# Final RMSNorm tail of the last layer: broadcast of the inverse norm and the order and engines of the output scaling

A Trainium2 kernel in Tile, reviewed for correctness before it was run.

## The reference

~~~python
import math
import jax, jax.numpy as jnp
from jax import lax
import numpy as np
D_MODEL = 1024
BATCH = 1
SEQ = 1024
DEPTH = 2
N_META = 16
CHUNK = 64
N_PAD = (-N_META) % CHUNK
DN_HEADS = 4
DN_HEAD_DIM = 128
DN_WIDTH = DN_HEADS * DN_HEAD_DIM
SC_GROUPS = 4
SC_WIDTH = D_MODEL - DN_WIDTH
MIX_WIDTH = DN_WIDTH + SC_WIDTH
DN_CONV = 3
SC_CONV = 3
D_FF = ((-(-8 * D_MODEL // 3) + 255) // 256) * 256
RMS_EPS = 1e-6
L2_EPS = 1e-6
IN_SIZES = (3 * DN_WIDTH, DN_WIDTH, 2 * DN_HEADS, 2 * DN_HEADS, SC_WIDTH, SC_WIDTH, SC_WIDTH)
IN_WIDTH = 4 * DN_WIDTH + 4 * DN_HEADS + 3 * SC_WIDTH
kernel_name = "hymba_gdn_shortconv_encoder"
def rmsnorm(x, w):
    xf = x.astype(jnp.float32)
    y = xf * lax.rsqrt(jnp.mean(xf * xf, axis=-1, keepdims=True) + RMS_EPS)
    return (y * w.astype(jnp.float32)).astype(x.dtype)
def l2norm(x):
    xf = x.astype(jnp.float32)
    return xf * lax.rsqrt(jnp.sum(xf * xf, axis=-1, keepdims=True) + L2_EPS)
def depthwise_conv_centred(x, w):
    K, C = w.shape
    return lax.conv_general_dilated(
        x, w.astype(x.dtype)[:, None, :], window_strides=(1,),
        padding=[(K // 2, K // 2)], dimension_numbers=('NWC', 'WIO', 'NWC'),
        feature_group_count=C)
def chunk_gated_delta_rule(q, k, v, g, beta):
    Bsz, T, H, Dk = q.shape
    Dv = v.shape[-1]
    N = T // CHUNK
    def to_chunks(t):
        return jnp.swapaxes(t.reshape((Bsz, N, CHUNK) + t.shape[2:]), 2, 3)
    q = to_chunks(q) * (Dk ** -0.5)
    k = to_chunks(k)
    v = to_chunks(v)
    g = to_chunks(g)
    beta = to_chunks(beta)
    G = jnp.cumsum(g, axis=-1)
    incl = jnp.tril(jnp.ones((CHUNK, CHUNK), dtype=bool))
    strict = jnp.tril(jnp.ones((CHUNK, CHUNK), dtype=bool), -1)
    decay_mat = jnp.exp(jnp.where(incl, G[..., :, None] - G[..., None, :], -jnp.inf))
    kb = k * beta[..., None]
    vb = v * beta[..., None]
    M = jnp.where(strict, jnp.einsum('bnhid,bnhjd->bnhij', kb, k) * decay_mat, 0.0)
    A = M + jnp.eye(CHUNK, dtype=M.dtype)
    u = lax.linalg.triangular_solve(A, vb, left_side=True, lower=True, unit_diagonal=True)
    w = lax.linalg.triangular_solve(A, kb * jnp.exp(G)[..., None], left_side=True, lower=True,
                                    unit_diagonal=True)
    attn = jnp.einsum('bnhid,bnhjd->bnhij', q, k) * decay_mat
    q_dec = q * jnp.exp(G)[..., None]
    k_dec = k * jnp.exp(G[..., -1:] - G)[..., None]
    g_last = jnp.exp(G[..., -1])
    def step(S, inp):
        u_c, w_c, qd_c, kd_c, a_c, gl_c = inp
        v_new = u_c - jnp.einsum('bhcd,bhde->bhce', w_c, S)
        o = jnp.einsum('bhcd,bhde->bhce', qd_c, S) + jnp.einsum('bhij,bhje->bhie', a_c, v_new)
        S = S * gl_c[..., None, None] + jnp.einsum('bhcd,bhce->bhde', kd_c, v_new)
        return S, o
    S0 = jnp.zeros((Bsz, H, Dk, Dv), jnp.float32)
    xs = tuple(jnp.moveaxis(t, 1, 0) for t in (u, w, q_dec, k_dec, attn, g_last))
    _, o = lax.scan(step, S0, xs)
    o = jnp.transpose(o, (1, 0, 3, 2, 4))
    return o.reshape(Bsz, T, H, Dv)
def hybrid_mixer(h, w_in, conv_qkv_w, a_log, dt_bias, dn_norm_w, sc_conv_w, w_out):
    Bsz, L, _ = h.shape
    proj = h @ w_in.astype(h.dtype)
    idx = list(np.cumsum(IN_SIZES)[:-1])
    qkv, z, b_raw, a_raw, sc_b, sc_c, sc_h = jnp.split(proj, idx, axis=-1)
    qkv = jax.nn.silu(depthwise_conv_centred(qkv, conv_qkv_w))
    q, k, v = jnp.split(qkv, 3, axis=-1)
    q = l2norm(q.reshape(Bsz, L, DN_HEADS, DN_HEAD_DIM))
    k = l2norm(k.reshape(Bsz, L, DN_HEADS, DN_HEAD_DIM))
    v = v.reshape(Bsz, L, DN_HEADS, DN_HEAD_DIM).astype(jnp.float32)
    beta = jax.nn.sigmoid(b_raw.astype(jnp.float32)).reshape(Bsz, L, 2, DN_HEADS)
    g = -jnp.exp(a_log.astype(jnp.float32)) * jax.nn.softplus(
        a_raw.astype(jnp.float32).reshape(Bsz, L, 2, DN_HEADS) + dt_bias.astype(jnp.float32))
    def lpad(t):
        return jnp.pad(t, ((0, 0), (N_PAD, 0)) + ((0, 0),) * (t.ndim - 2))
    def flip(t):
        return jnp.flip(t, axis=1)
    qp, kp, vp, gp, bp = lpad(q), lpad(k), lpad(v), lpad(g), lpad(beta)
    o_fwd = chunk_gated_delta_rule(qp, kp, vp, gp[:, :, 0], bp[:, :, 0])
    o_bwd = flip(chunk_gated_delta_rule(flip(qp), flip(kp), flip(vp),
                                        flip(gp[:, :, 1]), flip(bp[:, :, 1])))
    o = (o_fwd + o_bwd)[:, N_PAD:]
    o = o * lax.rsqrt(jnp.mean(o * o, axis=-1, keepdims=True) + RMS_EPS)
    zf = z.astype(jnp.float32).reshape(Bsz, L, DN_HEADS, DN_HEAD_DIM)
    o = (o * dn_norm_w.astype(jnp.float32) * jax.nn.silu(zf)).reshape(Bsz, L, DN_WIDTH)
    o = o.astype(h.dtype)
    y_sc = sc_b * depthwise_conv_centred(sc_c * sc_h, sc_conv_w)
    mix = jnp.concatenate([o, y_sc], axis=-1)
    return mix @ w_out.astype(h.dtype)
def swiglu(h, w_gate_up, w_down):
    gate, up = jnp.split(h @ w_gate_up.astype(h.dtype), 2, axis=-1)
    return (jax.nn.silu(gate) * up) @ w_down.astype(h.dtype)
def setup_inputs(seed: int = 0) -> dict:
    key = jax.random.key(seed)
    ks = jax.random.split(key, 16)
    f32 = jnp.float32
    x = jax.random.normal(ks[0], (BATCH, SEQ, D_MODEL), f32)
    meta_tokens = jax.random.normal(ks[1], (N_META, D_MODEL), f32)
    norm1_w = 1.0 + 0.01 * jax.random.normal(ks[2], (DEPTH, D_MODEL), f32)
    w_in = jax.random.normal(ks[3], (DEPTH, D_MODEL, IN_WIDTH), f32) * D_MODEL ** -0.5
    conv_qkv_w = jax.random.normal(ks[4], (DEPTH, DN_CONV, 3 * DN_WIDTH), f32) * DN_CONV ** -0.5
    a_log = jnp.log(jax.random.uniform(ks[5], (DEPTH, 2, DN_HEADS), f32, minval=1.0, maxval=16.0))
    dt = jnp.exp(jax.random.uniform(ks[6], (DEPTH, 2, DN_HEADS), f32,
                                    minval=math.log(1e-3), maxval=math.log(1e-1)))
    dt_bias = dt + jnp.log(-jnp.expm1(-dt))
    dn_norm_w = 1.0 + 0.01 * jax.random.normal(ks[7], (DEPTH, DN_HEAD_DIM), f32)
    sc_conv_w = jax.random.normal(ks[8], (DEPTH, SC_CONV, SC_WIDTH), f32) * SC_CONV ** -0.5
    w_out = jax.random.normal(ks[9], (DEPTH, MIX_WIDTH, D_MODEL), f32) * MIX_WIDTH ** -0.5
    norm2_w = 1.0 + 0.01 * jax.random.normal(ks[10], (DEPTH, D_MODEL), f32)
    w_gate_up = jax.random.normal(ks[11], (DEPTH, D_MODEL, 2 * D_FF), f32) * D_MODEL ** -0.5
    w_down = jax.random.normal(ks[12], (DEPTH, D_FF, D_MODEL), f32) * D_FF ** -0.5
    final_norm_w = 1.0 + 0.01 * jax.random.normal(ks[13], (D_MODEL,), f32)
    return {"x": x, "meta_tokens": meta_tokens, "norm1_w": norm1_w, "w_in": w_in,
            "conv_qkv_w": conv_qkv_w, "a_log": a_log, "dt_bias": dt_bias,
            "dn_norm_w": dn_norm_w, "sc_conv_w": sc_conv_w, "w_out": w_out,
            "norm2_w": norm2_w, "w_gate_up": w_gate_up, "w_down": w_down,
            "final_norm_w": final_norm_w}
def reference(x, meta_tokens, norm1_w, w_in, conv_qkv_w, a_log, dt_bias, dn_norm_w,
              sc_conv_w, w_out, norm2_w, w_gate_up, w_down, final_norm_w):
    Bsz = x.shape[0]
    meta = jnp.broadcast_to(meta_tokens.astype(x.dtype)[None], (Bsz, N_META, D_MODEL))
    h = jnp.concatenate([meta, x], axis=1)
    for l in range(DEPTH):
        h = h + hybrid_mixer(rmsnorm(h, norm1_w[l]), w_in[l], conv_qkv_w[l], a_log[l],
                             dt_bias[l], dn_norm_w[l], sc_conv_w[l], w_out[l])
        h = h + swiglu(rmsnorm(h, norm2_w[l]), w_gate_up[l], w_down[l])
    h = rmsnorm(h, final_norm_w)
    return h[:, N_META:]
_drawn_inputs = setup_inputs
def setup_inputs(seed=0):
    import zlib
    import numpy as np
    out = dict(_drawn_inputs(seed))
    spreads = {}
    factors = {'meta_tokens': 2.865,
     'norm1_w': 3.116,
     'dn_norm_w': 8.0,
     'norm2_w': 6.153,
     'final_norm_w': 5.486}
    for name, (base, spread) in spreads.items():
        noise = np.random.default_rng([zlib.crc32(name.encode()), seed]).standard_normal(out[name].shape)
        drawn = base * np.exp(spread * noise) if base else spread * noise
        out[name] = __import__('jax').numpy.asarray(drawn.astype(out[name].dtype))
    for name, factor in factors.items():
        out[name] = (out[name] * factor).astype(out[name].dtype)
    return out
~~~

## The kernel before

This version passed the check below.

Parts that the change does not touch are left out, as marked.

~~~python
from contextlib import ExitStack
import concourse.bass as bass
import concourse.tile as tile
from concourse import mybir
from concourse._compat import with_exitstack
F32 = mybir.dt.float32
F32R = mybir.dt.float32r
BF16 = mybir.dt.bfloat16
AF = mybir.ActivationFunctionType
ALU = mybir.AluOpType
DEPTH = 2
D = 1024
KT = 8
NMETA = 16
L = 1040
H = 4
HD = 128
FT = 22
EPS = 1e-6
WK = 4
BIG = 1e30
C_ID, C_UT, C_LT, C_NF, C_NB, C_SEL, C_SEL2, C_MISC = 0, 128, 256, 384, 512, 640, 656, 672
C_W = 673
P_L = 65
P_N1, P_N2, P_CV, P_SC, P_DN = 0, 8, 16, 52, 64
P_W = 2 * P_L + 8
FULL = [(0, 348), (348, 694), (694, 1040)]
TAIL = [(16, 528), (528, 1040)]
FIN = [(16, 528), (528, 784), (784, 1040)]
NF = 4
NP = (FT - NF) // 2
@with_exitstack
def trunk(ctx: ExitStack, tc: tile.TileContext, xT, w_in, w_ba, w_out, w_gu, w_dn,
          par_d, alog_d, dtb_d, cst_d, eye_d, out):
    nc = tc.nc
    sb = ctx.enter_context(tc.tile_pool(name="sb", bufs=1))
    wp = ctx.enter_context(tc.tile_pool(name="wp", bufs=3))
    dram = ctx.enter_context(tc.tile_pool(name="dram", bufs=1, space=bass.MemoryType.DRAM))
    psp = ctx.enter_context(tc.tile_pool(name="psp", bufs=2, space=bass.MemoryType.PSUM))
# ... lines 40 to 43 left out
    def big(tag, dt=F32):
        return sb.tile([128, 4, L], dt, tag=tag, name=nm(tag))
    def row(tag, dt=F32, bufs=1):
        return sb.tile([128, L], dt, tag=tag, bufs=bufs, name=nm(tag))
    def t2k(tag):
        return sb.tile([128, 4, 128], F32, tag="ck2", bufs=5, name=nm(tag))
    def c4k(tag="c"):
        return sb.tile([128, L], F32, tag="c", bufs=2, name=nm(tag))
    def bank(tag):
        return psp.tile([128, 512], F32, tag=tag, bufs={"acc": 3, "a": 1, "f": 2, "b": 2}[tag], name=nm("p" + tag))
# ... lines 54 to 62 left out
    def after(ins, prev):
        if prev is not None:
            tc.add_manual_dep(ins.ins, prev.ins.name, dep, reason="order")
# ... lines 66 to 77 left out
    par = sb.tile([128, P_W], F32, name="par")
    dma(par, par_d)
    ones = sb.tile([128, 128], F32, name="ones")
    nc.vector.memset(ones, 1.0)
    epsc = sb.tile([128, 1], F32, name="epsc")
# ... lines 83 to 88 left out
    def wsplit(src, hi, lo, raw=None):
        kk = src.shape[1]
        if raw is None:
            raw = wp.tile([128, WK, 128], F32, tag="raw", bufs=2, name=nm("raw"))
# ... lines 93 to 95 left out
    def wload(src, nk):
        res = []
        step = min(nk, WK)
        for k0 in range(0, nk, step):
            kk = min(step, nk - k0)
            hi = wp.tile([128, WK, 128], F32R, tag="whi", name=nm("whi"))
            lo = wp.tile([128, WK, 128], F32R, tag="wlo", name=nm("wlo"))
# ... lines 103 to 106 left out
    def dense(ws, xs, chunks, evac, pool=None):
        for (n0, n1) in chunks:
            n = n1 - n0
            ps = (pool or pacc)()
            K = len(xs)
# ... lines 112 to 133 left out
    def split_scaled(h, wcol, xh, xl):
        act(out=xh, in_=h, func=AF.Copy, scale=wcol)
        return stt(out=xl, in0=h, scalar=wcol, in1=xh.bitcast(F32), op0=ALU.mult, op1=ALU.subtract)
    def add_sq(h, ss, first, add=nc.vector.tensor_tensor, dve=False, prev=None):
        if first:
            after(act(out=ss, in_=h, func=AF.Square), prev)
# ... lines 140 to 146 left out
    cols = {}
    def finish_rstd(ss, chunks):
        for j, (n0, n1) in enumerate(chunks):
            n = n1 - n0
# ... lines 151 to 153 left out
            nc.vector.reciprocal(out=ss[:, n0:n1], in_=ss[:, n0:n1])
    def finish_bc(ss, n0, n1, dst, ps=None):
        e = (n1 - n0) // 4
        sums = ps is None
# ... lines 158 to 168 left out
    S = [(("a0", "a1", "a2"), "a3"), (("b0", "b1", "b2"), "b3")]
    def new_x(tags):
        (t0, t1, t2), r = tags
        A, B, C = big(t0, F32R), big(t1, F32R), big(t2, F32R)
        R = [row(r, F32R, 3) for _ in range(3)] + [row(r + "f", F32R)]
# ... lines 174 to 213 left out
    def first_sums():
        for i, m in enumerate((0, 4, 1, 5, 2, 6, 3, 7)):
            square(i, m)
        finish_bc(ss, 0, L, dram.tile([4, 260], F32, name=nm("rsd")), fps)
    ident = sb.tile([128, 128], F32, name="ident")
    utri = sb.tile([128, 128], F32, name="utri")
    ltri = sb.tile([128, 128], F32, name="ltri")
    sel = sb.tile([128, 36], F32, name="sel")
    sel2 = sb.tile([128, 16], F32, name="sel2")
    misc = sb.tile([128, 1], F32, name="misc")
# ... lines 224 to 234 left out
    alog = sb.tile([128, 2, 8], F32, name="alog")
    dtb = sb.tile([128, 2, 8], F32, name="dtb")
# ... lines 237 to 239 left out
    for l in range(DEPTH):
        last = l == DEPTH - 1
        X, Y = S[l % 2], S[1 - l % 2]
# ... lines 243 to 265 left out
        szd = dram.tile([4, 128, L], F32, name=nm("szd"))
        yd = dram.tile([4, 128, L], F32, name=nm("yd"))
        vkd = dram.tile([9, 128, 2, 512], F32, name=nm("vkd"))
        aqd = dram.tile([9, 2, 128, 512], F32, name=nm("aqd"))
        gd = dram.tile([72, 128], F32, name=nm("gd"))
        rnd = dram.tile([8, L], F32, name=nm("rnd"))
        od = dram.tile([9, 128, 512], F32, name=nm("od"))
        hd = dram.tile([KT, 128, L], F32, name=nm("hd"))
        m0d = dram.tile([2, 2, 4, 16, 16], F32, name=nm("m0d"))
        rsd = [dram.tile([4, 260], F32, name=nm("rsd")) for _ in range(2)]
        off = sb.tile([128, 2, 128], F32, tag="off", name=nm("off"))
# ... lines 277 to 293 left out
        def gates():
# ... lines 295 to 299 left out
            def small(n):
                return sb.tile([128, 2, 9, 4], F32, tag=n, name=nm(n))
# ... lines 302 to 321 left out
            ts(out=sv[0], in0=sv[0], scalar1=0.0, scalar2=None, op0=ALU.max)
            stt(out=sv[0], in0=sv[3], scalar=2.0, in1=sv[0], op0=ALU.mult, op1=ALU.add)
            nA = scr[:, 600:608]
            act(out=nA, in_=alog[:, l, :], func=AF.Exp)
            ts(out=nA, in0=nA, scalar1=-1.0, scalar2=None, op0=ALU.mult)
            for d in range(2):
                tt(out=g[:, d], in0=sv[0][:, 36 * d:36 * d + 36].rearrange("p (c h) -> p c h", c=9),
                   in1=nA[:, 4 * d:4 * d + 4].unsqueeze(1).to_broadcast([128, 9, 4]), op=ALU.mult)
                ts(out=g[:, d, 0, :], in0=g[:, d, 0, :], scalar1=mask16, scalar2=None, op0=ALU.mult)
# ... lines 331 to 339 left out
            dma(gd, grows)
            tt(out=fl(nGb), in0=fl(negG), in1=sv[0][:, 72:144], op=ALU.subtract)
            act(out=fl(negE), in_=psG[:, 0:72], func=AF.Exp)
            ts(out=fl(negE), in0=fl(negE), scalar1=-1.0, scalar2=None, op0=ALU.mult)
# ... lines 344 to 359 left out
        def k_out(c):
# ... lines 361 to 363 left out
            for h in range(H):
                nc.tensor.transpose(ps[0:n, h * 128:(h + 1) * 128], KTt[:, h, s0:s0 + n], ident)
            kt = t2k("kt")
            act(out=kt[0:n].rearrange("p a b -> p (a b)"), in_=ps[0:n], func=AF.Copy)
            adma(vkd[c, 0:n, 1, :], kt[0:n].rearrange("p a b -> p (a b)"))
        at0 = [sb.tile([16, 4, 16], F32, tag=f"at0{d}", name=nm("at0")) for d in range(2)]
        P0 = [sb.tile([16, 4, 16], F32, tag=f"P0{d}", name=nm("P0")) for d in range(2)]
        dirs0 = [0] if last else [0, 1]
        dtd = dram.tile([9, 2, 128, 512], F32, name=nm("dtd"))
# ... lines 373 to 378 left out
        def chunk_p(c):
            if not Pd:
                Pd.extend(sb.tile([128, 4 * L], F32, tag=f"P{d}", name=nm("P")) for d in range(2))
                Pv.extend(p[:, 0:4096].rearrange("p (q i) -> p q i", i=128) for p in Pd)
                p_ = sb.tile([128, 4 * L], F32, tag=Y[0][2], name=nm("ptm"))
# ... lines 384 to 388 left out
            for d in (dirs0 if c == 0 else (0, 1)):
                gr = ptm[(2 * c + d) % 8]
                adma(gr[0:n, :, 0:n], gd[36 * d + 4 * c:36 * d + 4 * c + 4, 0:n].partition_broadcast(n))
                for h in range(H):
                    stt(out=gr[0:n, h, 0:n], in0=gr[0:n, h, 0:n], scalar=nGb[0:n, d, c, h:h + 1], in1=off[0:n, d, 0:n], op0=ALU.subtract, op1=ALU.add)
                act(out=gr[0:n, :, 0:n], in_=gr[0:n, :, 0:n], func=AF.Exp, scale=-1.0)
                adma(dtd[c, d].rearrange("p (h i) -> p h i", h=4)[0:n, :, 0:n], gr[0:n, :, 0:n])
                dst = P0[d] if c == 0 else Pv[d][:, 4 * c - 4:4 * c, :]
                tt(out=dst, in0=kk[0:n, :, 0:n], in1=gr[0:n, :, 0:n], op=ALU.mult)
                if c == 0:
                    def meta(d=d):
                        mt = t2k("mt").rearrange("p a b -> p (a b)")[0:4].rearrange("p (w a b) -> p w a b", w=2, a=16)
                        Wm, Zm = mt[:, 0], mt[:, 1]
                        Tm = t2k("mt").rearrange("p a b -> p (a b)")[0:4, 0:256].rearrange("p (a b) -> p a b", a=16)
                        dma(m0d[d, 0].rearrange("h j i -> j h i"), P0[d])
                        dma(Wm, m0d[d, 0])
                        dma(Zm, eye_d[0:4, :, :][:, 0:16, 0:16])
                        for s in (range(15, 0, -1) if d == 0 else range(0, 15)):
                            r0, r1, a0, a1 = (0, s, s, 16) if d == 0 else (s + 1, 16, 0, s + 1)
                            sh = [4, r1 - r0, a1 - a0]
                            ptt(out=Tm[:, r0:r1, a0:a1], in0=Wm[:, r0:r1, s:s + 1].to_broadcast(sh), in1=Zm[:, s:s + 1, a0:a1].to_broadcast(sh), op=ALU.mult)
                            ptt(out=Zm[:, r0:r1, a0:a1], in0=Zm[:, r0:r1, a0:a1], in1=Tm[:, r0:r1, a0:a1], op=ALU.subtract)
                        dma(m0d[d, 1], Zm)
                        dma(P0[d], m0d[d, 1].rearrange("h j i -> j h i"))
                    metas.append(meta)
            if c in (0, 5) and metas:
                metas.pop(0)()
        def chunk_a(c):
            n, s0 = span(c)
            qk = bank("b").rearrange("p (h i) -> p h i", h=4)
            low(lambda: [mm(qk[0:n, h, 0:n], KTt[:, h, s0:s0 + n], QT[:, h, s0:s0 + n], start=True, stop=True) for h in range(H)])
            for d in (dirs0 if c == 0 else (0, 1)):
                dt_ = t2k("dt")
                adma(dt_[0:n, :, 0:n], dtd[c, d].rearrange("p (h i) -> p h i", h=4)[0:n, :, 0:n])
                tt(out=at0[d] if c == 0 else dt_, in0=qk[0:n, :, 0:n], in1=dt_[0:n, :, 0:n], op=ALU.mult)
                if c > 0:
                    dma(aqd[c, d], dt_.rearrange("p a b -> p (a b)"))
        B = [slice(32 * b, 32 * b + 32) for b in range(4)]
# ... lines 427 to 429 left out
        def sub_start():
            nonlocal Tm
            tmp0.append(big(Y[0][2]))
            Tm = sb.tile([128, 2, 128], F32, tag="off", name=nm("Tm")).rearrange("p a b -> p (a b)")
# ... lines 434 to 452 left out
        def invert(d):
            P_ = Pv[d]
            W, Xi = subs[d]
            tmp = tmp0[0] if d == 0 else big(Y[0][2])
            XB = tmp[:, 3, 0:1024].rearrange("p (q c) -> p q c", q=32)
            ZB = W.rearrange("p a b -> p (a b)").rearrange("p (q i) -> p q i", q=32)
# ... lines 459 to 463 left out
            QS = tmp[:, 2, 0:1024].rearrange("p (q c) -> p q c", q=32)
# ... lines 465 to 468 left out
            def first():
                for qs in halves:
                    ps = fb(32)
                    low(lambda: [mm(ps[B[s], q - qs.start, :], P_[B[f], q, B[s]], XB[B[f], q, :], start=True, stop=True, skip_group_check=True)
                                 for q in range(qs.start, qs.stop) for (f, s) in pairs])
                    for (f, s) in pairs:
                        act(out=QS[B[s], qs, :], in_=ps[B[s]], func=AF.Copy, scale=-1.0)
            def second_third():
                f0, s0 = pairs[0]
                fo, so = 32 * (f0 % 2), 32 * (s0 % 2)
                for qs in halves:
                    ps = fb(32)
                    def turn(q):
                        for (f, s) in pairs:
                            mm(ps[B[f], q - qs.start, :], QS[B[s], q, :], P_[B[s], q, B[s]], start=True, stop=True, skip_group_check=True)
                        mm(ps[B[s0], q - qs.start, :], P_[B[s0], q, B[s0]], QS[B[s0], q, :], start=True, stop=True, skip_group_check=True)
                    low(lambda: [turn(q) for q in range(qs.start, qs.stop)])
                    for (f, s) in pairs:
                        act(out=P_[B[f], qs, B[s]], in_=ps[B[f]], func=AF.Copy)
# ... lines 488 to 491 left out
            F_, S_ = (slice(0, 64), slice(64, 128)) if d == 0 else (slice(64, 128), slice(0, 64))
            def fourth_fifth(q4, q5):
                ps = fb(64)
                def turn(q):
                    if q4 is not None:
                        mm(ps[S_, q, :], P_[F_, 8 * q4 + q, S_], X64[F_, 8 * q4 + q, :], start=True, stop=True, skip_group_check=True)
                    if q5 is not None:
                        mm(ps[F_, q, :], X64[S_, 8 * q5 + q, :], P_[S_, 8 * q5 + q, S_], start=True, stop=True, skip_group_check=True)
                low(lambda: [turn(q) for q in range(8)])
                if q4 is not None:
                    act(out=X64[S_, 8 * q4:8 * q4 + 8, :], in_=ps[S_], func=AF.Copy, scale=-1.0)
                if q5 is not None:
                    act(out=P_[F_, 8 * q5:8 * q5 + 8, S_], in_=ps[F_], func=AF.Copy)
            return [first, second_third] + [lambda a=a, b=b: fourth_fifth(a, b) for a, b in ((0, None), (1, 0), (2, 1), (3, 2), (None, 3))]
        l2s = {}
        def sums(which, q, sq_):
            if which not in l2s:
                l2s[which] = bank("f")
            for j, (n0, n1) in enumerate([(260 * j, 260 * j + 260) for j in range(4)]):
                mm(l2s[which][32 * j:32 * j + 32, :n1 - n0], sel[:, 3 - q:35 - q], sq_[:, n0:n1], start=(q == 0), stop=(q == 3), skip_group_check=True)
            if q == 3 and which == "k":
                normalise(KTt, l2s["k"], 4)
            elif q == 3:
                query_lengths(l2s["q"])
        def query_lengths(l2):
            r4 = t2k("r4").rearrange("p a b -> p (a b)")[:, 0:260]
            nc.vector.tensor_copy(r4, l2[:, 0:260])
            for h in range(H):
                qdma(rnd[h].rearrange("(a c) -> a c", a=4), r4.rearrange("(a b) c -> a b c", b=32)[:, h, :])
            rows = t2k("rows").rearrange("p a b -> p (a b)")[0:36, 0:128]
            nc.gpsimd.memset(rows, 0.0)
            for h in range(H):
                qdma(rows[9 * h:9 * h + 1, 0:16], rnd[h:h + 1, 0:16])
                qdma(rows[9 * h + 1:9 * h + 9, :], rnd[h, 16:L].rearrange("(c p) -> c p", p=128))
            def turn():
                ps = pa()
                low(lambda: nc.tensor.transpose(ps[:, 0:36], rows, ident[0:36, 0:36]))
                ts(out=g[:, 0].rearrange("p c h -> p h c"), in0=ps[:, 0:36].rearrange("p (h c) -> p h c", h=4), scalar1=HD * EPS, scalar2=HD * EPS * EPS, op0=ALU.mult, op1=ALU.add)
            jobs.append(turn)
        def lengths(which, q, row_, buf):
            act(out=row_, in_=row_, func=AF.Silu)
            act(out=buf, in_=row_, func=AF.Square)
            jobs.append(lambda: sums(which, q, buf))
        seq = (4, 5, 6, 7, 0, 1, 2, 3)
        opened = []
# ... lines 537 to 539 left out
        if l == 0:
            opened = [trow(), trow()]
            ws = [pre.pop(4), pre.pop(5)]
            for n0n1 in FULL:
                for t, w, pool in zip(opened, ws, (None, lambda: bank("f"))):
                    dense(w, x, [n0n1], to_row_late(t), pool)
                    if n0n1[1] == L and pool is None:
                        first_sums()
                        gate_rows()
        for pos, i in enumerate(seq):
# ... lines 550 to 561 left out
            dst = (QT if i < 4 else KTt)[:, hh, :]
            if l == 0 and pos == 0:
                pre[seq[2]] = wload(w_in[l, seq[2]], KT)
            conv(t, dst, P_CV + 3 * i, whi_done[0] if l == 0 and pos == 0 else None)
            if i >= 4:
                lengths("k", hh, dst, t)
            if pos == 2:
                g, negG, nGb, negE, gl, bkd = gates()
            nxt = seq[pos + 1] if pos < 7 else 8
            if nxt not in pre and pos + 1 >= len(opened):
                pre[nxt] = wload(w_in[l, nxt], KT)
            if pos == 3:
                jobs.append(None)
                jobs.extend([lambda c=c: k_out(c) for c in range(9)])
                jobs2.extend([None, None] + [lambda c=c: chunk_p(c) for c in range(9)])
        for hh in range(4):
            lengths("q", hh, QT[:, hh, :], c4k("sq"))
        qs_ = jobs[-4:]
        del jobs[-4:]
        jobs.extend([None, None, None, lambda: [f() for f in qs_]])
        sub_start()
        substitute(0)
# ... lines 584 to 597 left out
        def v_store(i, v, c0):
            ps = pa()
            if c0 == 0:
                low(lambda: nc.tensor.transpose(ps[0:16, 0:128], v[:, 0:16], ident))
                vm = t2k("vm")[0:16, 0, :]
                here = tc.cur_priority
                at_prio(evp[0])
# ... lines 605 to 608 left out
            else:
                vt = v[:, 16 + 128 * (c0 - 1):16 + 128 * (c0 + 3)]
                for c in range(4):
                    low(lambda: nc.tensor.transpose(ps[:, c * 128:(c + 1) * 128], vt[:, 128 * c:128 * c + 128], ident))
                act(out=vt, in_=ps, func=AF.Copy)
                adma(vkd[c0:c0 + 4, :, 0, i * 128:(i + 1) * 128].rearrange("c p e -> p c e"), vt.rearrange("p (c e) -> p c e", c=4))
        ca = [0, 1, 8, 2, 7, 3, 6, 4, 5]
        for i in range(4):
# ... lines 617 to 622 left out
            act(out=v, in_=v, func=AF.Silu)
            jobs.extend([lambda i=i, v=v, c0=c0: v_store(i, v, c0) for c0 in (0, 1, 5)])
        def sc_tile(i):
            t0 = trow()
# ... lines 627 to 645 left out
        for j, q in enumerate((4, 5, 0, 6, 7, 1, 2, 3)):
            lov[0] = j < 2
            if j == 1:
                jobs2.extend([lambda c=c: chunk_a(c) for c in ca])
            if j == 3:
                jobs3.extend(invert(1))
# ... lines 652 to 658 left out
        evp[0] = None
        assert not (jobs or jobs2 or jobs3)
        top = tc.cur_priority
        rec = sb.tile([128, 4 * L], F32, tag=Y[0][2], name=nm("rec"))
        O = QT
        St = [t2k("S") for _ in range(2)]
        qso = [t2k("qs") for _ in range(2)]
        vvs = [c4k("vv") for _ in range(2)]
        bk = [[bank("f"), bank("f")], [bank("b"), bank("b")]]
# ... lines 668 to 673 left out
        def scan_step(d, c, first, final):
# ... lines 675 to 693 left out
            else:
# ... lines 695 to 698 left out
                for h in range(H):
                    stt(out=r[0:n, h, :], in0=ks[0:n, h, :], scalar=negE[0:n, d, c, h:h + 1], in1=V[0:n, h, :], op0=ALU.mult, op1=ALU.add)
            need_o = not (c == 0 and d == 0)
            qs = None
            if need_o and not first:
                qs = qso[d]
                for h in range(H):
# ... lines 706 to 720 left out
            extra = None
            if c == 0 and d == 1:
                vr2 = b0
                for h in range(H):
# ... lines 725 to 727 left out
            if need_o:
                po = b1
                for h in range(H):
                    mm(po[0:n, h, :], As[h], vn[0:n, h, :], start=True, stop=extra is None, skip_group_check=True)
                    if extra is not None:
                        mm(po[0:n, h, :], at0[0][:, h, :], extra[0:n, h, :], start=False, stop=True, skip_group_check=True)
            if not final:
                for h in range(H):
# ... lines 736 to 739 left out
            if need_o:
                pof = po[0:n].rearrange("p h e -> p (h e)")
                if c > 0 and c not in done:
                    done.add(c)
                    if first:
# ... lines 745 to 750 left out
        def finalize(c, n, s0, pof, qs, sz):
# ... lines 752 to 762 left out
            st = sb.tile([128, 4], F32, tag="st", bufs=2, name=nm("st"))
# ... lines 764 to 784 left out
        hb = [big(X[0][0]), big(X[0][1])]
        hr = [hb[m // 4][:, m % 4, :] for m in range(KT)]
        t0 = o0
        yh = big(X[0][2], F32R)
# ... lines 789 to 795 left out
        for j, (n0, n1) in enumerate(chunks):
            for t, (hi, lo) in zip(yt, ys):
                after(act(out=hi[:, n0:n1], in_=t[:, n0:n1], func=AF.Copy), read.get((1, 2)) if j and not last else None)
                tt(out=lo[:, n0:n1], in0=t[:, n0:n1], in1=hi[:, n0:n1].bitcast(F32), op=ALU.subtract)
        def add_h(m, then=None):
# ... lines 801 to 804 left out
            return f
        def next_norm(m, xm, wcol, ss):
            def f(n0, n1):
                split_scaled(hr[m][:, n0:n1], wcol, xm[0][:, n0:n1], xm[1][:, n0:n1])
                add_sq(hr[m][:, n0:n1], ss[:, n0:n1], m == 0)
            return f
        for m in range(KT):
            dma(hr[m][:, t0:L], hsrc[m][:, t0:L])
            dense(wload(w_out[l, m, :, 4:8, :], 4), ys, chunks, add_h(m))
        mmp[0] = None
        oh, ol = (sb.tile([128, 4, L], F32R, tag=f"P{d}", name=nm("o")) for d in range(2))
        E = (L - o0) // 4
        NB = 2 * E
# ... lines 818 to 828 left out
        at_prio(base + 3000000)
        ss = row("rstd")
        def out_part(z, m):
            dense(wload(w_out[l, m, :, 0:4, :], 4), os_, hcut[z], add_h(m), pwide)
            v, sv = half(hr[m][:, o0:L], z), half(ss[:, o0:L], z)
            if m == 0:
                act(out=sv, in_=v, func=AF.Square)
            else:
                sq = c4k("sq")[:, 0:NB].rearrange("p (g e) -> p g e", g=2)
                act(out=sq, in_=v, func=AF.Square)
                tt(out=sv, in0=sv, in1=sq, op=ALU.add)
            for (n0, n1) in hcut[z]:
                dma(hd[m][:, n0:n1], hr[m][:, n0:n1])
# ... lines 842 to 856 left out
        ad = dram.tile([FT, 128, L], F32, name=nm("ad"))
        ring = [None]
        wn = [0]
        def wslot(early=False):
            i = 0 if early else wn[0] % 7
            wn[0] += not early
            if i in (0, 2, 4):
                return tuple(wp.tile([128, WK, 128], F32R, tag=t, name=nm(t)) for t in ("whi", "wlo"))
# ... lines 865 to 879 left out
        CW = E if E * 4 > 1024 else NB
        NJ = NB // CW
        def prod(ps, w, t, j, first, stop=True):
            nk = w[0].shape[1]
            for k in range(nk):
                cs = slice(CW * j, CW * j + CW)
                th, tl = (t[0][k], t[1][k]) if isinstance(t[0], list) else (t[0][:, k, :], t[1][:, k, :])
                mm(ps[:, :CW], w[0][:, k, :], th[:, cs], start=first and k == 0, stop=False, skip_group_check=True)
                mm(ps[:, :CW], w[0][:, k, :], tl[:, cs], start=False, stop=False, skip_group_check=True)
                mm(ps[:, :CW], w[1][:, k, :], th[:, cs], start=False, stop=stop and k == nk - 1, skip_group_check=True)
        def raw4(tag):
            if tag == "raw":
                return wp.tile([128, WK, 128], F32, tag="raw", bufs=2, name=nm("raw"))
            return t2k("rw")
        def part(t, z, j):
            v = half(t[:, o0:L], z)
# ... lines 896 to 901 left out
        NE = 4
        early, bks0 = {}, {}
        def early_part(f, q):
            A = raw4("raw")
# ... lines 906 to 913 left out
        npar = sb.tile([128, 4], F32, tag="npar", name=nm("npar"))
        ts(out=npar, in0=par[:, l * P_L + P_N2:l * P_L + P_N2 + 4], scalar1=-1.0, scalar2=None, op0=ALU.mult)
        X0, X1 = hb
        T = {}
        for m in range(KT):
            out_part(0, m)
            if m > 0:
                if m in (1, 5):
                    T[("B11", "B21")[m // 4]] = t_tile((Y[0][0], X[0][2])[m // 4])
                t_split_w(T[("B11", "B21")[(m - 1) // 4]], m - 1, 0)
        for m in range(KT + 2):
            if m < KT:
                out_part(1, m)
            if m == 0:
# ... lines 928 to 957 left out
        for f, q in ((1, 1), (2, 0), (2, 1), (3, 0), (3, 1)):
            early_part(f, q)
        finish_bc(ss, o0, L, rsd[0])
        SEVEN = ("P5", "P3", "P2", "P1", "P6", "P7", "P4")
        BH = {"P2": (1, 0), "P3": (1, 1), "P1": (0, 0), "P7": (0, 0), "P4": (1, 0)}
        NBK = NP // 3
        UNITS = [(p, b, m) for p in SEVEN for b in range(NBK) for m in range(4)]
        td = dram.tile([NP, 128, NB], F32, name=nm("td"))
# ... lines 966 to 990 left out
        def s_sum(which, n):
            S = s_raw(n)
# ... lines 993 to 996 left out
        def s_under(f):
# ... lines 998 to 1002 left out
            for n in ns:
                S = s_raw(n)
# ... lines 1005 to 1015 left out
        def w_unit(u):
# ... lines 1017 to 1019 left out
            if i in (0, 4, 6):
                hi, lo = (wp.tile([128, WK, 128], F32R, tag=t, name=nm(t)).rearrange("p a b -> p (a b)")[:, 0:384] for t in ("whi", "wlo"))
# ... lines 1022 to 1059 left out
        def t_pair(t):
            p, i = SEVEN[t // NP], t % NP
            hi, lo = t_slot(t)
            r = dw.pop(("b", t), None)
            held.pop(t, None)
            if p in ("P5", "P6"):
                r = t_raw(i)
# ... lines 1067 to 1075 left out
        LEAD = 5
        under = [[] for _ in UNITS]
        for n in range(12):
            under[n + 3].append(lambda n=n: s_sum("S2", n))
            under[n + 49].append(lambda n=n: s_sum("S3", n))
        for t in range(4, NP * 7):
            u = max(0, 4 * (t // 3 - 1) - 1 + t % 3)
            under[max(0, u - 4)].append(lambda t=t: t_load(t))
            under[u].append(lambda t=t: t_pair(t))
        for u in range(LEAD, len(UNITS)):
            under[u - LEAD].append(lambda u=u: w_unit(u))
        def down_begins(p):
            if p is p1_[0]:
# ... lines 1089 to 1103 left out
        for f in range(FT):
# ... lines 1105 to 1110 left out
            W = {}
# ... lines 1112 to 1120 left out
            for n, a in ([("S3", A21), ("A22", A22), ("S4", s2t), ("A12", A12)] if end else
                         [("S4", s2t), ("S3", A21), ("A12", A12), ("A22", A22)]):
                if f >= NE or n != "A12":
                    W[n] = w_op(a)
            adds = s_under(f)
# ... lines 1126 to 1161 left out
            else:
                for j in range(NJ):
                    for p in (p1, p5, p3, p6, p7, p2, p4):
                        p(j)
            gv, uv, rv = g[:, o0:L], u[:, o0:L], ss[:, o0:L]
            tt(out=gv, in0=gv, in1=rv, op=ALU.mult)
            tt(out=uv, in0=uv, in1=rv, op=ALU.mult)
# ... lines 1169 to 1177 left out
        hb = [big(X[0][0]), big(X[0][1])]
        hr = [hb[m // 4][:, m % 4, :] for m in range(KT)]
        dw["B"] = flat(Y[0][1])
        ax = big(X[0][2], F32R)
# ... lines 1182 to 1186 left out
        def plain_row(f):
            u = dw.pop(("u", f))
            del held["u", f], held["v", f]
            lo = row(X[1], F32R, 3) if f < 3 else row(X[1] + "f", F32R)
# ... lines 1191 to 1203 left out
        TO = {"P2": (0, 0, ALU.add), "P1": (0, 0, ALU.add), "P5": (1, 1, ALU.add), "P3": (0, 1, ALU.add),
              "P6": (0, 1, ALU.add), "P7": (1, 1, ALU.add), "P4": (1, 0, ALU.add)}
        FIRST = {"P2": (0, 0), "P5": (1, 1), "P3": (0, 1), "P7": (1, 0)}
        bks, begun = {}, {}
        for i in range(NF):
            u = (42, 44, 46, 70)[i]
            under[u - 3].append(lambda i=i: plain_load(i))
            under[u].append(lambda i=i: plain_row(i))
        for u, (p, b, m) in enumerate(UNITS):
            if b == 1 and p in FIRST:
                dh, z = FIRST[p]
                q = 4 * dh + m
                after(dma(half(hr[q][:, o0:L], z), half(hd[q][:, o0:L], z)), begun[u - 2])
            at[0] = u
            for fn in under[u]:
                fn()
            if last and u == 77:
                for q in range(KT):
                    last_weights(q)
            if not last and u >= len(UNITS) - 2:
                pre["dn", u - len(UNITS) + 2] = wload(w_dn[l, u - len(UNITS) + 2, :, 0:NF, :], NF)
            if p in ("P5", "P2", "P1") and b == 0:
                for j in range(NJ):
                    bks[m, j] = pbank()
            wh, wl = dw.pop(("w", u))
            for j in range(NJ):
                ps = bks[m, j]
                cs = slice(CW * j, CW * j + CW)
                for k in range(3):
                    th, tl = t_slot(3 * (u // 4) + k)
                    st = p in ("P2", "P5", "P1") and b == 0 and k == 0
                    en = b == NBK - 1 and k == 2
                    one = mm(ps[:, :CW], wh[:, k, :], th[:, cs], start=st, stop=False, skip_group_check=True)
                    begun.setdefault(u, one)
                    mm(ps[:, :CW], wh[:, k, :], tl[:, cs], start=False, stop=False, skip_group_check=True)
                    mm(ps[:, :CW], wl[:, k, :], th[:, cs], start=False, stop=en, skip_group_check=True)
                if b == NBK - 1:
                    dh, z, op = TO[p]
                    h = part(hr[4 * dh + m], z, j)
                    read_out[u] = tt(out=h, in0=pin(ps), in1=h, op=op)
        if not last:
            x = new_x(Y)
        ss = row("rstd")
        if not last:
            for m in range(KT):
                then = next_norm(m, x[m], par[:, (l + 1) * P_L + P_N1 + m:(l + 1) * P_L + P_N1 + m + 1], ss)
                dense(pre.pop(("dn", m)) if m < 2 else wload(w_dn[l, m, :, 0:NF, :], NF), rest, chunks, add_h(m, then), pwide)
                dma(hd[m], hr[m])
        else:
            def last_scale(n0, n1, ps, e):
                r = c4k("r")[:, 0:e]
                act(out=r, in_=ps[:, 0:e], func=AF.Sqrt, scale=1.0 / D, bias=cols["eps"])
                nc.vector.reciprocal(out=r, in_=r)
                pb = bank("b")
                for j in range(4):
                    mm(pb[:, e * j:e * j + e], pick[:, j, :], r, start=True, stop=True)
                act(out=ss[:, n0:n1], in_=pb[:, 0:n1 - n0], func=AF.Copy)
                return pb[:, 0:n1 - n0]
            def scaled(q, n0, n1, mul, by, store):
                h = hr[q][:, n0:n1]
                mul(out=h, in0=h, in1=by, op=ALU.mult)
                store(out[q, :, n0 - 16:n1 - 16], h)
            pend = []
            pick = t2k("pick")
            nc.gpsimd.memset(pick, 0.0)
            for j in range(4):
                nc.gpsimd.memset(pick[32 * j:32 * j + 1, j, :], 1.0)
            for (n0, n1) in FIN:
                e = (n1 - n0) // 4
                sv = ss[:, n0:n1]
                ps = bank("a")
                def summed(v, first, end):
                    for j in range(4):
                        mm(ps[32 * j:32 * j + 32, 0:e], ones[:, 0:32], v[:, e * j:e * j + e], start=first, stop=end, skip_group_check=True)
                for m in range(KT):
                    h = hr[m][:, n0:n1]
                    dense(wds[m], rest, [(n0, n1)], add_h(m), pwide)
                    if m < KT - 1:
                        add_sq(h, sv, m == 0)
                    else:
                        summed(sv, True, False)
                        sq = c4k("sq")[:, 0:n1 - n0]
                        act(out=sq, in_=h, func=AF.Square)
                        summed(sq, False, True)
                    act(out=h, in_=h, func=AF.Copy, scale=par[:, 2 * P_L + m:2 * P_L + m + 1])
                    if pend:
                        pend.pop(0)()
                pb = last_scale(n0, n1, ps, e)
                if n1 < L:
                    pend = [lambda q=q, n0=n0, n1=n1, mul=tt if n0 == 16 and q > 5 else ptt: scaled(q, n0, n1, mul, ss[:, n0:n1], dma) for q in range(KT)]
            for q in range(KT):
                mul, by = (ptt, sv) if q in (3, 6) else (tt, pb)
                scaled(q, n0, n1, mul, by, (dma, adma)[q % 2])
        if not last:
            finish_bc(ss, 0, L, rsd[1])
        hsrc = hd
_NAMES = ["xT", "w_in", "w_ba", "w_out", "w_gu", "w_dn", "par", "alog", "dtb", "cst", "eye"]
def layout(**inp):
    import numpy as np
    f = lambda n: np.asarray(inp[n], dtype=None)
    a = {}
    h = np.concatenate([f("meta_tokens"), f("x")[0]], axis=0)
    a["xT"] = np.ascontiguousarray(h.T).reshape(8, 128, L)
    def tiles(w, kt):
        d, k, m = w.shape
        return np.ascontiguousarray(w.reshape(d, kt, 128, m // 128, 128).transpose(0, 3, 2, 1, 4))
    wi = f("w_in")
    order = [wi[:, :, 0:2048]]
    for i in range(4):
        for base in (2576, 3088, 2064):
            order.append(wi[:, :, base + 128 * i:base + 128 * i + 128])
    a["w_in"] = tiles(np.concatenate(order, axis=2), 8)
    a["w_ba"] = np.ascontiguousarray(wi[:, :, 2048:2064].reshape(DEPTH, 8, 128, 16).transpose(0, 2, 1, 3))
    a["w_out"] = tiles(f("w_out"), 8)
    gu = tiles(f("w_gate_up"), 8)
    a["w_gu"] = np.ascontiguousarray(gu.reshape(DEPTH, 2, FT, 128, 8, 128).transpose(0, 2, 1, 3, 4, 5))
    a["w_dn"] = tiles(f("w_down"), FT)
    par = np.zeros((128, P_W), np.float32)
    for l in range(DEPTH):
        o = l * P_L
        par[:, o + P_N1:o + P_N1 + 8] = f("norm1_w")[l].reshape(8, 128).T
        par[:, o + P_N2:o + P_N2 + 8] = f("norm2_w")[l].reshape(8, 128).T
        par[:, o + P_CV:o + P_CV + 36] = f("conv_qkv_w")[l].reshape(3, 12, 128).transpose(2, 1, 0).reshape(128, 36)
        par[:, o + P_SC:o + P_SC + 12] = f("sc_conv_w")[l].reshape(3, 4, 128).transpose(2, 1, 0).reshape(128, 12)
        par[:, o + P_DN] = f("dn_norm_w")[l]
    par[:, 2 * P_L:2 * P_L + 8] = f("final_norm_w").reshape(8, 128).T
    a["par"] = par
    a["alog"] = np.ascontiguousarray(f("a_log").reshape(DEPTH, 8))
    a["dtb"] = np.ascontiguousarray(f("dt_bias").reshape(DEPTH, 8))
    cst = np.zeros((128, C_W), np.float32)
    i = np.arange(128)
    cst[:, C_ID:C_ID + 128] = np.eye(128)
    cst[:, C_UT:C_UT + 128] = i[:, None] <= i[None, :]
    cst[:, C_LT:C_LT + 128] = i[:, None] >= i[None, :]
    cst[:, C_NF:C_NF + 128] = np.where(i[:, None] > i[None, :], BIG, 0.0)
    cst[:, C_NB:C_NB + 128] = np.where(i[:, None] < i[None, :], BIG, 0.0)
    cst[:, C_SEL:C_SEL + 16] = np.eye(4).reshape(1, 16)
    cst[0:16, C_SEL2:C_SEL2 + 16] = np.eye(16)
# ... lines 1342 to 1346 left out
def kernel(**inputs):
# ... lines 1348 to 1353 left out
    for name in _NAMES:
        arrays[f"in_{name}"] = lay[name]
        args.append(nc.dram_tensor(f"in_{name}", lay[name].shape, mybir.dt.from_np(lay[name].dtype), kind="ExternalInput").ap())
    args.append(nc.dram_tensor("out_0", (8, 128, 1024), F32, kind="ExternalOutput").ap())
# ... lines 1358 to 1363 left out
~~~

## The change

The last layer's output norm broadcasts 1/rms from four 32-partition groups to all 128 partitions. The new version does so with four K=32 matmuls on a single 128-wide selector tile, in place of four K=128 matmuls on a four-plane selector. The last chunk takes the factor straight from PSUM and skips the copy to `ss`. The deferred scaling of earlier chunks is rebalanced between VectorE and GpSimd, and during the last chunk it is issued earlier in each step but the last, so the tail ends sooner.

~~~diff
--- before.py
+++ after.py
@@ -1255,20 +1255,21 @@
                 act(out=r, in_=ps[:, 0:e], func=AF.Sqrt, scale=1.0 / D, bias=cols["eps"])
                 nc.vector.reciprocal(out=r, in_=r)
                 pb = bank("b")
                 for j in range(4):
-                    mm(pb[:, e * j:e * j + e], pick[:, j, :], r, start=True, stop=True)
-                act(out=ss[:, n0:n1], in_=pb[:, 0:n1 - n0], func=AF.Copy)
+                    mm(pb[:, e * j:e * j + e], pick[32 * j:32 * j + 32, :], r[32 * j:32 * j + 32, :], start=True, stop=True, skip_group_check=True)
+                if n1 < L:
+                    act(out=ss[:, n0:n1], in_=pb[:, 0:n1 - n0], func=AF.Copy)
                 return pb[:, 0:n1 - n0]
             def scaled(q, n0, n1, mul, by, store):
                 h = hr[q][:, n0:n1]
                 mul(out=h, in0=h, in1=by, op=ALU.mult)
                 store(out[q, :, n0 - 16:n1 - 16], h)
             pend = []
-            pick = t2k("pick")
+            pick = t2k("pick")[:, 0, :]
             nc.gpsimd.memset(pick, 0.0)
             for j in range(4):
-                nc.gpsimd.memset(pick[32 * j:32 * j + 1, j, :], 1.0)
+                nc.gpsimd.memset(pick[32 * j:32 * j + 1, :], 1.0)
             for (n0, n1) in FIN:
                 e = (n1 - n0) // 4
                 sv = ss[:, n0:n1]
                 ps = bank("a")
@@ -1277,24 +1278,25 @@
                         mm(ps[32 * j:32 * j + 32, 0:e], ones[:, 0:32], v[:, e * j:e * j + e], start=first, stop=end, skip_group_check=True)
                 for m in range(KT):
                     h = hr[m][:, n0:n1]
                     dense(wds[m], rest, [(n0, n1)], add_h(m), pwide)
+                    if n1 == L and pend and m < KT - 1:
+                        pend.pop(0)()
                     if m < KT - 1:
                         add_sq(h, sv, m == 0)
                     else:
                         summed(sv, True, False)
                         sq = c4k("sq")[:, 0:n1 - n0]
                         act(out=sq, in_=h, func=AF.Square)
                         summed(sq, False, True)
                     act(out=h, in_=h, func=AF.Copy, scale=par[:, 2 * P_L + m:2 * P_L + m + 1])
-                    if pend:
+                    if pend and (n1 < L or m == KT - 1):
                         pend.pop(0)()
                 pb = last_scale(n0, n1, ps, e)
                 if n1 < L:
-                    pend = [lambda q=q, n0=n0, n1=n1, mul=tt if n0 == 16 and q > 5 else ptt: scaled(q, n0, n1, mul, ss[:, n0:n1], dma) for q in range(KT)]
+                    pend = [lambda q=q, n0=n0, n1=n1, mul=ptt if q < (6 if n0 == 16 else 2) else tt: scaled(q, n0, n1, mul, ss[:, n0:n1], dma) for q in range(KT)]
             for q in range(KT):
-                mul, by = (ptt, sv) if q in (3, 6) else (tt, pb)
-                scaled(q, n0, n1, mul, by, (dma, adma)[q % 2])
+                scaled(q, n0, n1, tt, pb, (dma, adma)[q % 2])
         if not last:
             finish_bc(ss, 0, L, rsd[1])
         hsrc = hd
 _NAMES = ["xT", "w_in", "w_ba", "w_out", "w_gu", "w_dn", "par", "alog", "dtb", "cst", "eye"]
~~~

## The check

The check is the build for the chip, then a run in the instruction-level simulator with its race detector on. The run must end, and the outputs must be finite and agree with the reference within bounds. The ways it can end:

A. it passes
B. a data race: two accesses to the same memory (SBUF, PSUM or DRAM) that nothing orders, a PSUM bank conflict among them
C. a semaphore race: a wait that different increments can meet, or an increment or clear that is not ordered with a wait and can change what the wait sees
D. deadlock or hang: instructions wait on each other for ever, whether the build finds the cycle, the simulator stops, or the run times out
E. NaN or inf turns up in an output or on the way
F. wrong values: finite, but they differ from the reference by more than the check allows
G. a read of memory that was never written or still holds another tile's data, or an access out of bounds
H. the build refuses the kernel: no space, an operand or instruction that the hardware rules do not allow, or a check of the builder such as low-precision accumulation
I. the chip stops the program with an error

## The review, before the run

**Row-tiled broadcast (least trust).** `pick[32 * j:32 * j + 32, :]` against `r[32 * j:32 * j + 32, :]` has K=32, M=128 and N=e, where e is 128, 64 and 64. All four products go to the same `pb` bank, on all four quadrants, in disjoint columns `e*j : e*j+e`.

The old products used K=128, so they occupied all row groups. The new ones sit in row groups 0, 32, 64 and 96 and may overlap in the array. The Trainium skill's page "PSUM — Partial Sum Buffer" says that writes from different row tiles into one bank and quadrant can collide. Its measurements put the error at four or more fp32 columns per matmul, and these have at least 64.

The row-tiled matmuls in `invert` avoid this. In `first`, `second_third` and `fourth_fifth`, each quadrant of a bank receives from one row group only. They therefore give no precedent for the new pattern.

The four matmuls are on one engine in program order, write disjoint bytes, and share a tile whose dependencies Tile tracks by bank. A detector built on engine order and semaphores sees them as ordered. One that models concurrent row tiles would report a bank conflict. No line of the kernel closes this; it is the main route to failure.

**Legality.** Start partitions 0, 32, 64 and 96 with K=32 fp32 operands already occur in `invert` through `B[s]`. M=128 is an ordinary width, and row tiling with full columns is a legal shape. `pb` is one 2 KiB bank, and 4e is at most 512 fp32.

**Values.** `summed` uses `ones[:, 0:32]`, so every row of group j holds the same sum. `pick` has a one only at row 32j of each group. The product is exactly `r[32j, :]` for columns e·j onward, the same as before.

**Uninitialised reads.** `pick` is now `[:, 0, :]` of the tile. It is zeroed in full and then has its four rows set, all on GpSimd under Tile's tracking. `ps` is written on all 128 partitions for e columns before Sqrt, so `r` is complete. Each `start=True` clears only the written-bits of the bank, not the data of earlier columns. The old code relied on the same behaviour.

**Skipped copy.** With `if n1 < L`, `ss[:, 784:1040]` keeps raw square sums. The only users of that range after `last_scale` were the `(ptt, sv)` cases, which are gone. The last loop reads `pb` for all eight tiles. `tt` takes one PSUM and one SBUF input, which VectorE allows. `ptt` never sees PSUM.

**Pending list counts.**
- Chunk 0 starts with none and queues eight.
- Chunk 1 has `n1 < L`: the early pop is off and the late pop runs for m=0..7, giving eight pops. It then queues eight more.
- Chunk 2: the early pop runs for m=0..6 and the late pop for m=7, giving eight in all.

Nothing is dropped, and no tile is scaled twice. The lambdas bind `q`, `n0`, `n1` and `mul` as defaults.

**In-place hazards.** An early pop touches `hr[q][:, 528:784]` while the current step touches columns 784:1040. It reads `ss[:, 528:784]`, which the chunk-1 copy wrote; the current `add_sq` writes `ss[:, 784:1040]`. The final-weight multiply of chunk 1 comes earlier in program order and on the same tile, so Tile orders it.

**Slots.** `pick` still takes one `ck2` slot. `r` and `sq` still share the two `c` slots in the same order. `pb` of chunks 0 and 1 is released after the ACT copy as before; `pb` of chunk 2 lives to the end with no later claimant. Bank "a" is used as before. Nothing here introduces a wait cycle.

**Semaphores.** None are manual in the changed code.

**Numerics.** The selection by 1.0 is unchanged. The last chunk's tiles 3 and 6 now use the PSUM value instead of its copy, which is the same fp32 number.

Chances: A 0.60, B 0.28, C 0.01, D 0.02, E 0.01, F 0.03, G 0.01, H 0.03, I 0.01.

Forecast: A.

## The result

The version failed with a data race.

~~~text
PsumBankConflict: PSUM bank conflict (core 0): PE WRITE(pb_2551_24496) and the earlier PE WRITE(pb_2551_24496) both use PSUM bank 1, partitions 0-31, and nothing orders them: the earlier instruction is PE instruction #15419 and engine PE is only synchronized with PE instructions through #15403. PSUM collision: two Tensor Engine matmuls from different row tiles (stationary operands at SBUF partitions 0 and 32, tiling mode 32x128) write the same PSUM bank quadrant (partitions 0-127 and 0-127) without ordering. The PE array runs different row tiles of one tiling mode concurrently; on trn2 this is NRT error 1004 (PSUM_COLLISION) at 4 or more fp32 columns per matmul and silently wrong sums at 1-2 columns. Order the two with a semaphore wait, or put them on different banks. (neuron-cc's scheduler fences such pairs, in a pass concourse does not run; Tile serializes the accesses to each PSUM bank.)
Prior Instruction I-24497 :  PE Matmult wait:S[Pool_49]>=94 out=[dt.float32@pb_2551_24496_set:[[512, 128], [1, 128]]] in=[dt.float32@r_2550_24493_set:[[1040, 32], [1, 128]], dt.float32@pick_2533_24337_set:[[512, 32], [1, 128]]] start_tensor_calc=True stop_tensor_calc=True tile_size=(32, 128) tile_position=(0, 0)  update:S[PE_49]++1
Current Instruction I-24498 :  PE Matmult wait:S[Pool_49]>=95 out=[dt.float32@pb_2551_24496_set+128:[[512, 128], [1, 128]]] in=[dt.float32@r_2550_24493_set+33280:[[1040, 32], [1, 128]], dt.float32@pick_2533_24337_set+16384:[[512, 32], [1, 128]]] start_tensor_calc=True stop_tensor_calc=True tile_size=(32, 128) tile_position=(32, 0)  update:S[PE_49]++1
~~~

## The repair

A later version passed the same check. Against the failing version:

~~~diff
--- before.py
+++ after.py
@@ -1250,31 +1250,31 @@
                 dense(pre.pop(("dn", m)) if m < 2 else wload(w_dn[l, m, :, 0:NF, :], NF), rest, chunks, add_h(m, then), pwide)
                 dma(hd[m], hr[m])
         else:
             def last_scale(n0, n1, ps, e):
                 r = c4k("r")[:, 0:e]
                 act(out=r, in_=ps[:, 0:e], func=AF.Sqrt, scale=1.0 / D, bias=cols["eps"])
                 nc.vector.reciprocal(out=r, in_=r)
                 pb = bank("b")
                 for j in range(4):
-                    mm(pb[:, e * j:e * j + e], pick[32 * j:32 * j + 32, :], r[32 * j:32 * j + 32, :], start=True, stop=True, skip_group_check=True)
+                    mm(pb[:, e * j:e * j + e], pick[:, j, :], r, start=True, stop=True)
                 if n1 < L:
                     act(out=ss[:, n0:n1], in_=pb[:, 0:n1 - n0], func=AF.Copy)
                 return pb[:, 0:n1 - n0]
             def scaled(q, n0, n1, mul, by, store):
                 h = hr[q][:, n0:n1]
                 mul(out=h, in0=h, in1=by, op=ALU.mult)
                 store(out[q, :, n0 - 16:n1 - 16], h)
             pend = []
-            pick = t2k("pick")[:, 0, :]
+            pick = t2k("pick")
             nc.gpsimd.memset(pick, 0.0)
             for j in range(4):
-                nc.gpsimd.memset(pick[32 * j:32 * j + 1, :], 1.0)
+                nc.gpsimd.memset(pick[32 * j:32 * j + 1, j, :], 1.0)
             for (n0, n1) in FIN:
                 e = (n1 - n0) // 4
                 sv = ss[:, n0:n1]
                 ps = bank("a")
                 def summed(v, first, end):
                     for j in range(4):
                         mm(ps[32 * j:32 * j + 32, 0:e], ones[:, 0:32], v[:, e * j:e * j + e], start=first, stop=end, skip_group_check=True)
                 for m in range(KT):
                     h = hr[m][:, n0:n1]
~~~

## Which parts matter

Each of these was run through the same check:

- only the part of the repair at lines 1259 to 1259 (from `mm(pb[:, e * j:e * j + e], pick[32 * j:32 * j + 32, :], r[32 * j:32 * `) of the failing version: was refused by the build ("IndexError: too many indices for AP: access pattern is 2-dimensional, but 3 were indexed /   line 1361, in kernel: trunk(tc, *args) /   line 1294, in trunk: pb = last_scale(n0, n1, ps, e)")
- only the part of the repair at lines 1268 to 1271 (from `pick = t2k("pick")[:, 0, :]`) of the failing version: was refused by the build ("AssertionError: matmul output partition dimension mismatch: expected 512 (lhsT free dimension), but got 128 /   line 1361, in kernel: trunk(tc, *args) /   line 1294, in trunk: pb = last_scale(n0, n1, ps, e)")

## Why

**The lines.** The fault is in `last_scale`: `mm(pb[:, e * j:e * j + e], pick[32 * j:32 * j + 32, :], r[32 * j:32 * j + 32, :], start=True, stop=True, skip_group_check=True)`. For each j, the stationary operand starts at partition 32j and has 32 rows, so the four matmuls sit in four different row tiles. All four write `pb` from `bank("b")` on partitions 0-127, so they share one PSUM bank and all four quadrants. Only the columns differ.

**How the message arises.** The printed output pattern has 128 columns. In `FIN` only the chunk `(16, 528)` gives e = 512 / 4 = 128, so this is the first call of `last_scale`.

The earlier instruction has `tile_position=(0, 0)` and writes at offset 0, which is j = 0. The later one has `tile_position=(32, 0)` and writes at offset 128, which is j = 1. Its operand offsets agree: 33280 = 32 × 1040 in `r`, and 16384 = 32 × 512 in `pick`.

The only wait printed on the later instruction is `S[Pool_49]>=95`; the earlier one has `S[Pool_49]>=94`. These fit the separate GpSimd memsets of `pick` for j = 0 and j = 1, though the text does not name the producers. Neither wait covers the other matmul. The tool says that PE is synchronized with PE only through #15403, while the j = 0 matmul is #15419.

Program order on PE does not close this, since row tiles of one tiling mode may run at the same time. Disjoint columns do not close it either, since the conflict is by bank and quadrant.

**The repair.** The matmul goes back to `mm(pb[:, e * j:e * j + e], pick[:, j, :], r, start=True, stop=True)`. Its contraction covers all 128 partitions, so every product uses the same full set of rows and there are no separate row tiles. This removes the concurrency itself and does not merely quiet the check. The values stay the same, because plane j of `pick` is zero except in row 32j.

The `pick` lines restore the four-plane selector that this matmul indexes. The part runs show that the two groups belong together. The matmul line alone is refused with "too many indices for AP", because `pick` is still two-dimensional. The `pick` lines alone are refused with "expected 512 (lhsT free dimension), but got 128", because the old slice then covers 4 × 128 columns. Neither part reached the simulator.

The repaired version keeps `if n1 < L:` around the copy to `ss`, the new places of `pend.pop(0)()`, the new split of `ptt` and `tt`, and the last loop that reads `pb`. It passes with all of them, so on their own they do not cause this failure.

**Not settled.**
- The tool reports one pair. The pairs with j = 2 and 3, and the later chunks, have the same form, but the message does not name them and they were not run on their own.
- The repair also drops `skip_group_check=True`; its effect alone was not run.
- The message says that Tile serializes the accesses to each PSUM bank, yet no PE wait stands on the later matmul. Nothing shown explains why.
- The message itself offers a semaphore wait or different banks as remedies. Neither was run.

## On a chip

Yes, very likely: the Trainium skill's page "PSUM — Partial Sum Buffer" reports that two TensorE writes from different row tiles of one tiling mode into one bank and quadrant raise error 1004 at four or more fp32 columns per matmul, and these have 128 or 64. The tool message says the same of trn2. This kernel itself was not run on a chip.

## The review in hindsight

The review found the place and the mechanism, called it the part deserving least trust, and still forecast A, with 0.28 on B.

The step that went wrong is the weighing of two detectors. The review wrote "A detector built on engine order and semaphores sees them as ordered", and that one that models concurrent row tiles "would report a bank conflict". Its chances leaned on the first, with the four matmuls said to "share a tile whose dependencies Tile tracks by bank"; the check's detector is of the second kind. The review pointed to no wait that would make one matmul hold for the other.

The review had already written the facts against this: different row groups, the same bank and quadrants, at least 64 columns, and a measured error from four columns up. It had also seen that in the row-tiled code of `invert` each quadrant receives from one row group only. The new loop breaks that pattern, so the clean record of `invert` could not vouch for it. The review ended this point with "No line of the kernel closes this"; an open suspicion with a measured chip error behind it should have decided the letter.

Nothing shown speaks against the rest. The `pend` counts, the skipped copy and the engine split all remain in the version that passed. The values of the row-tiled product were not tested by it, since the repair replaces that product.

## What to carry to other kernels

When a matmul is changed from full contraction to 32-row slices, list for each matmul its row tile (start partition of the stationary operand) and the bank and quadrants of its output. Two different row tiles of one tiling mode must not write one bank and quadrant unless something orders them; disjoint columns and program order on PE are not enough. Do not take it that Tile adds the wait: here the later matmul carried only a wait on Pool.
